# A change to a kernel

A Trainium2 kernel in Tile. Each change is traced through the code before it is run; then its result is given, and at the end why.

## The inputs

From the reference program:

~~~python
D_MODEL = 2048
BATCH = 1
SEQ = 256
DEPTH = 1
M_HEADS = 8
M_QK_DIM = 128
M_V_DIM = 256
M_CHUNK = 64
CONV_K = 4
M_QK = M_HEADS * M_QK_DIM
M_V = M_HEADS * M_V_DIM
D_HEADS = 8
D_QK_DIM = 128
D_V_DIM = 2 * D_QK_DIM
D_Q = D_HEADS * 2 * D_QK_DIM
D_V = D_HEADS * D_V_DIM
Q_BLOCK = 128
D_FF = -(-8 * D_MODEL // 768) * 256
EPS = 1e-6
IN_SIZES = (M_QK, M_QK, M_V, M_V, M_HEADS, M_HEADS, D_Q, D_Q, D_V, D_MODEL, D_MODEL)
N_IN = sum(IN_SIZES)
kernel_name = "hybrid_mlstm_diffattn_gated_block"
_drawn_inputs = setup_inputs
def setup_inputs(seed: int = 0) -> dict:
    key = jax.random.key(seed)
    ks = jax.random.split(key, 24)
    nrm = lambda k, shape, s: jax.random.normal(k, shape, jnp.float32) * s
    L = DEPTH
    f_bias = jnp.linspace(3.0, 6.0, M_HEADS, dtype=jnp.float32)[None, :] + nrm(ks[6], (L, M_HEADS), 0.1)
    return {
        "x": nrm(ks[0], (BATCH, SEQ, D_MODEL), 1.0),
        "attn_norm_w": 1.0 + nrm(ks[1], (L, D_MODEL), 0.02),
        "w_in": nrm(ks[2], (L, D_MODEL, N_IN), D_MODEL ** -0.5),
        "conv_w": nrm(ks[3], (L, CONV_K, 2 * M_QK), CONV_K ** -0.5),
        "conv_b": nrm(ks[4], (L, 2 * M_QK), 0.01),
        "b_igate": nrm(ks[5], (L, M_HEADS), 0.1),
        "b_fgate": f_bias,
        "mlstm_norm_w": 1.0 + nrm(ks[7], (L, M_V), 0.02),
        "lambda_q1": nrm(ks[8], (L, D_QK_DIM), 0.1),
        "lambda_k1": nrm(ks[9], (L, D_QK_DIM), 0.1),
        "lambda_q2": nrm(ks[10], (L, D_QK_DIM), 0.1),
        "lambda_k2": nrm(ks[11], (L, D_QK_DIM), 0.1),
        "diff_norm_w": 1.0 + nrm(ks[12], (L, D_V), 0.02),
        "w_branch_m": nrm(ks[13], (L, M_V, D_MODEL), M_V ** -0.5),
        "w_branch_d": nrm(ks[14], (L, D_V, D_MODEL), D_V ** -0.5),
        "w_out": nrm(ks[15], (L, D_MODEL, D_MODEL), D_MODEL ** -0.5),
        "ffn_norm_w": 1.0 + nrm(ks[16], (L, D_MODEL), 0.02),
        "w_ffn_gate": nrm(ks[17], (L, D_MODEL, D_FF), D_MODEL ** -0.5),
        "w_ffn_up": nrm(ks[18], (L, D_MODEL, D_FF), D_MODEL ** -0.5),
        "w_ffn_down": nrm(ks[19], (L, D_FF, D_MODEL), D_FF ** -0.5),
        "final_norm_w": 1.0 + nrm(ks[20], (D_MODEL,), 0.02),
    }
def setup_inputs(seed=0):
    import zlib
    import numpy as np
    out = dict(_drawn_inputs(seed))
    spreads = {}
    factors = {'attn_norm_w': 2.947,
     'conv_b': 62.071,
     'b_igate': 200.0,
     'mlstm_norm_w': 81.374,
     'lambda_k1': 2.859,
     'diff_norm_w': 64.996,
     'ffn_norm_w': 12.69,
     'final_norm_w': 23.781}
    for name, (base, spread) in spreads.items():
        noise = np.random.default_rng([zlib.crc32(name.encode()), seed]).standard_normal(out[name].shape)
        drawn = base * np.exp(spread * noise) if base else spread * noise
        out[name] = __import__('jax').numpy.asarray(drawn.astype(out[name].dtype))
    for name, factor in factors.items():
        out[name] = (out[name] * factor).astype(out[name].dtype)
    return out
~~~

## The kernel

This version passes the check below. Parts that the changes do not touch are left out, as marked.

~~~python
import math
import concourse.bass as bass
import concourse.tile as tile
from concourse import mybir
from concourse._compat import with_exitstack
from concourse.masks import make_identity
F32 = mybir.dt.float32
F32R = mybir.dt.float32r
I32 = mybir.dt.int32
AF = mybir.ActivationFunctionType
ALU = mybir.AluOpType
AX = mybir.AxisListType
P = 128
S = 256
TT = S // P
D = 2048
NK = D // P
NH = 8
DK = 128
DV = 256
DFF = 5632
CONV_K = 4
EPS = 1e-6
LAM_INIT = 0.8 - 0.6 * math.exp(-0.3 * 0)
NEG = -1.0e30
OFF_MQ, OFF_MK, OFF_MV, OFF_MO = 0, 1024, 2048, 4096
OFF_MI = 6144
OFF_DQ, OFF_DK, OFF_DV = 6160, 8208, 10256
OFF_GM, OFF_GD = 12304, 14352
N_C4 = 23
N_T2 = 9
N_RAW = 4
AHEAD = 4
TURN_OUT, TURN_BACK = 2, 10
ORDER = (
    "mq0 mk0 mo0 mo1 mv0 mv1 mq1 mk1 mo2 mo3 mv2 mv3 gm0 gm1 gm2 gm3 bm0 bm1 bm2 bm3 "
    "dq0 dk0 dv0 dq1 dk1 dv1 dq2 dk2 dv2 dq3 dk3 dv3 gd0 gd1 gd2 gd3 bd0 bd1 bd2 bd3"
)
N_WARM = (6, 2)
SHORT = set()
TURN = {"q0", "k0", "hm1", "hm2", "hm3", "dq", "dk", "hd3", "y", "x1", "g"}
@with_exitstack
def hybrid_block(ctx, tc, x, attn_norm_w, w_in, conv_w, conv_b, b_igate, b_fgate, mlstm_norm_w,
                 lambda_q1, lambda_k1, lambda_q2, lambda_k2, diff_norm_w, w_branch_m, w_branch_d,
                 w_out, ffn_norm_w, w_ffn_gate, w_ffn_up, w_ffn_down, final_norm_w, out):
    nc = tc.nc
    PS = bass.MemoryType.PSUM
    traced0 = len(nc.cur_bb.bb.instructions)
    cp = ctx.enter_context(tc.tile_pool(name="cp", bufs=1))
    wp = ctx.enter_context(tc.tile_pool(name="wp", bufs=5))
    c4p = ctx.enter_context(tc.tile_pool(name="c4p", bufs=N_C4))
    vap = ctx.enter_context(tc.tile_pool(name="vap", bufs=4))
    smp = ctx.enter_context(tc.tile_pool(name="smp", bufs=4))
    drp = ctx.enter_context(tc.tile_pool(name="drp", bufs=3, space=bass.MemoryType.DRAM))
    bankp = ctx.enter_context(tc.tile_pool(name="bankp", bufs=8, space=PS))
    def c4(shape, name, dt=F32):
        return c4p.tile(shape, dt, tag="c4", name=name)
    def c4v(shape, name, dt=F32):
        return vap.tile(shape, dt, tag="va", name=name)
    def small(shape, name, dt=F32, bufs=4):
        return smp.tile(shape, dt, tag=name, name=name, bufs=bufs)
    def t2(shape, name, dt=F32):
        return smp.tile(shape, dt, tag="t2", name=name, bufs=N_T2)
    def bank(name, shape=(P, 512)):
        return bankp.tile(list(shape), F32, tag="bank", name=name)
    def at():
        return bank("ps_at")
    class Side:
        def __init__(self):
            self.active, self.lanes, self.n = [], {}, 0
        def spawn(self, gen):
            t = [0, gen, False]
            self.active.append(t)
            return t
        def across(self, lane, kind, *rest):
            gen = across_task(kind, *rest)
            if kind in TURN and kind not in SHORT:
                self.spawn(gen)
            else:
                self.push(lane, gen)
        def push(self, lane, gen):
            self.lanes.setdefault(lane, []).append(gen)
        def tick(self):
            self.n += 1
            for q in self.lanes.values():
                if q and (not isinstance(q[0], list)):
                    q[0] = self.spawn(q[0])
            for t in list(self.active):
                if t[0] > 0:
                    t[0] -= 1
                    continue
                try:
                    t[0] = next(t[1]) or 0
                except StopIteration:
                    t[2] = True
                    self.active.remove(t)
                    for q in self.lanes.values():
                        if q and q[0] is t:
                            q.pop(0)
        def until(self, cond, what=""):
            while not cond():
                self.tick()
    side = Side()
    class Split:
        def __init__(self, n4, name, sums=()):
            self.hi, self.lo, self.ready, self.name = [None] * n4, [None] * n4, [False] * n4, name
            self.sums, self.shi, self.slo, self.get_tile = sums, {}, {}, c4
        def alloc(self, g):
            self.hi[g] = self.get_tile([P, 4, S], f"{self.name}h{g}", F32R)
            self.lo[g] = self.get_tile([P, 4, S], f"{self.name}l{g}", F32R)
            return self.hi[g], self.lo[g]
        def add_up(self, g, block):
            z = c4([P, 4, 2, P], "sums")
            out = [z[:, i] if len(block(0, 0).shape) == 3 else z[:, i].rearrange("p j (a s) -> p j a s", s=32)
                   for i in range(4)]
            a11, a12, a21, a22 = (block(t, h) for t in range(2) for h in range(2))
            for o, x, y, op in ((out[0], a12, a22, ALU.add), (out[1], a21, a22, ALU.subtract),
                                (out[2], out[0], a21, ALU.subtract), (out[3], a11, out[2], ALU.subtract)):
                nc.vector.tensor_tensor(out=o, in0=x, in1=y, op=op)
            self.shi[g] = c4([P, 4, 2, P], f"{self.name}sh{g}", F32R)
            self.slo[g] = c4([P, 4, 2, P], f"{self.name}sl{g}", F32R)
            nc.scalar.copy(out=self.shi[g], in_=z)
            nc.vector.tensor_tensor(out=self.slo[g], in0=z, in1=self.shi[g].bitcast(F32), op=ALU.subtract)
        def quarter(self, g, what, j):
            if what in ("a", "b", "c", "d"):
                i = "abcd".index(what)
                return self.shi[g][:, i, j], self.slo[g][:, i, j]
            t, h = what
            return self.get(4 * g + 2 * h + j, t)
        def get(self, kt, tt):
            sl = slice(tt * P, (tt + 1) * P)
            return self.hi[kt // 4][:, kt % 4, sl], self.lo[kt // 4][:, kt % 4, sl]
    def three(o, a, b, first, last):
        nc.tensor.matmul(o, lhsT=a[0], rhs=b[0], start=first, stop=False)
        nc.tensor.matmul(o, lhsT=a[0], rhs=b[1], start=False, stop=False)
        nc.tensor.matmul(o, lhsT=a[1], rhs=b[0], start=False, stop=last)
    def transpose_half(src, dst, g, pr, scale_col=None):
        hi, lo = dst.hi[g], dst.lo[g]
        ps = bank("ps_tr", (P, 2, S))
        for j in range(2):
            for tt in range(TT):
                nc.tensor.transpose(ps[:, j, tt * P:(tt + 1) * P], src(tt, 2 * pr + j), ident)
        if scale_col is None:
            h = hi[:, 2 * pr:2 * pr + 2]
            nc.scalar.copy(out=h, in_=ps)
            nc.vector.tensor_tensor(out=lo[:, 2 * pr:2 * pr + 2], in0=ps, in1=h.bitcast(F32),
                                    op=ALU.subtract)
        else:
# ... lines 149 to 151 left out
            for j in range(2):
                k = 2 * pr + j
                nc.vector.scalar_tensor_tensor(out=lo[:, k], in0=ps[:, j], scalar=scale_col(4 * g + k),
                                               in1=hi[:, k].bitcast(F32), op0=ALU.mult, op1=ALU.subtract)
    def across_task(kind, tile, dst, g, scale_col=None, rate=2):
        if kind in SHORT:
            yield from turn_short_task(tile, dst, g, scale_col, rate)
        elif kind in TURN:
            yield from turn_task(tile, dst, g, scale_col, rate)
        else:
            yield from transpose_task(lambda tt, j: tile[:, tt, j * P:(j + 1) * P], dst, g, scale_col)
    def transpose_task(src, dst, g, scale_col=None):
        yield 2
        dst.alloc(g)
        transpose_half(src, dst, g, 0, scale_col)
        yield 2
        transpose_half(src, dst, g, 1, scale_col)
        dst.ready[g] = True
    def turn(src, t, rate=2):
        for n in range(16):
            a, b = n // 4, n % 4
            i = src[32 * a:32 * a + 32].rearrange("p t (k q f) -> p t k q f", q=4, f=32)[:, :, :, b]
            o = t[32 * b:32 * b + 32].rearrange("p k (t q s) -> p t k q s", q=4, s=32)[:, :, :, a]
            nc.vector.transpose(out=o, in_=i)
            if n % rate == rate - 1:
                yield
    def turn_short_task(src, dst, g, scale_col=None, rate=2):
# ... lines 179 to 182 left out
        for k in range(0, 4, 2):
            if scale_col is None:
                nc.scalar.copy(out=hi[:, k:k + 2], in_=t[:, k:k + 2])
                nc.vector.tensor_tensor(out=lo[:, k:k + 2], in0=t[:, k:k + 2], in1=hi[:, k:k + 2].bitcast(F32),
# ... lines 187 to 197 left out
    def turn_task(src, dst, g, scale_col=None, rate=2):
        yield 1
        y = c4([P, 4, 4, TT, 32], "turned")
        for tt in range(TT):
# ... lines 202 to 204 left out
        d = drp.tile([4, 32, 4, 256], F32, tag="d", name="across")
        nc.gpsimd.dma_start(out=d.rearrange("a f b n -> (a f) (b n)"), in_=y.rearrange("p b k t s -> p (b k t s)"))
        del y
        yield TURN_OUT
        t = c4([P, 4, 4 * TT, 32], "across")
        for b in range(4):
            nc.gpsimd.dma_start(out=t[32 * b:32 * b + 32].rearrange("p a u s -> p a (u s)"),
                                in_=d[:, :, b].rearrange("a f n -> f a n"))
        yield TURN_BACK
        hi, lo = dst.alloc(g)
        z = None if scale_col is None else c4([P, 4, S], "scaled")
        for k in range(0, 4, 2):
            def i(k, n):
                return t[:, :, TT * k:TT * (k + n)].rearrange("p a u s -> p u a s")
            def o(x, k, n):
                return x[:, k:k + n].rearrange("p k (t a s) -> p (k t) a s", t=TT, s=32)
# ... lines 221 to 239 left out
    class Product:
        def __init__(self, xt, w, c0, kts, name, done, first_kt=0):
            self.xt, self.done, self.name, self.k0, self.c0, self.kts = xt, done, name, first_kt, c0, kts
            self.w = w.rearrange("(kt p) n -> p kt n", p=P)
            self.groups = [kts[i:i + 4] for i in range(0, len(kts), 4)]
            self.hooks, self.ahead, self.by_token, self.steps = {}, AHEAD, False, {}
    SEVEN = (("P3", (0, 1), None, (0, 1)), ("P1", (0, 0), None, (0, 0)), ("P2", (1, 0), None, "d"),
             ("P4", (1, 0), (1, 1), "a"), ("P5", (1, 1), (0, 1), "b"), ("P6", (0, 1), (1, 0), "c"),
             ("P7", (0, 0), (0, 1), (1, 0)))
    class Op:
        def __init__(self, pair, chunk, raw, half, add, uses, frees):
            self.pair, self.chunk, self.raw, self.half, self.add = pair, chunk, raw, half, add
            self.uses, self.frees, self.added, self.parts = uses, frees, False, None
        def sum_up(self):
            if self.add and not self.added:
                o, x = (feed.raw[g][:, 2 * h:2 * h + 2] for g, h in ((self.raw, self.half), self.add))
                nc.vector.tensor_tensor(out=o, in0=o, in1=x, op=ALU.add)
            self.added = True
        def split(self):
            self.sum_up()
            r = feed.raw[self.raw][:, 2 * self.half:2 * self.half + 2]
            hi = wp.tile([P, 2, 512], F32R, tag="wh", name=f"wh_{self.pair.name}")
            lo = wp.tile([P, 2, 512], F32R, tag="wl", name=f"wl_{self.pair.name}")
# ... lines 263 to 271 left out
    class Pair:
        def __init__(self, xt, wa, ca, wb, cb, chunks, sums, name, post, first_chunk=0):
            self.xt, self.chunks, self.sums, self.name, self.post, self.g0 = xt, chunks, sums, name, post, first_chunk
            self.cols = [(w.rearrange("(kt p) n -> p kt n", p=P), c) for w, c in ((wa, ca), (wb, cb))]
            self.banks, self.finished, self.ahead = {}, {}, AHEAD
# ... lines 277 to 301 left out
        def source(self, raw):
            ch, blk = raw
            w_, c = self.cols[blk]
            return w_[:, 4 * ch:4 * ch + 4, c:c + 512]
# ... lines 306 to 324 left out
        def after(self, b, ticks):
            while b not in self.finished or side.n < self.finished[b] + ticks:
                yield
    def quarters(pair):
        def op(o, i0, i1, op_):
            nc.vector.tensor_tensor(out=o, in0=i0, in1=i1, op=op_)
        ps = pair.banks
        yield from pair.after("P3", 2)
        s3, u, v, x = (t2([P, 512], f"q{i}") for i in range(4))
        nc.scalar.copy(out=s3, in_=ps["P3"])
        yield from pair.after("P6", 2)
        op(u, s3, ps["P6"], ALU.subtract)
        op(v, u, ps["P4"], ALU.add)
        yield
        op(x, v, ps["P5"], ALU.subtract)
        op(u, ps["P5"], u, ALU.subtract)
        for t, c, b, o, op_ in ((0, 0, "P1", s3, ALU.add), (1, 0, "P7", v, ALU.subtract),
                                (0, 1, "P2", u, ALU.add), (1, 1, "P8", x, ALU.add)):
            yield from pair.after(b, 2)
            op(o, ps[b], o, op_)
            yield t, c, o
    class Feed:
        def __init__(self):
            self.groups, self.units, self.nload, self.nsplit = [], [], 0, 0
            self.raw, self.parts, self.part = {}, {}, 0
        def add(self, p):
            if isinstance(p, Pair):
                p.plan(self)
                return
            p.unit0 = len(self.units)
            for g in p.groups:
                self.groups.append((p, g))
                for j in range(0, len(g), 2):
                    self.units.append((p, len(self.groups) - 1, j))
            p.units = list(range(p.unit0, len(self.units)))
        def load(self, hook=None):
# ... lines 361 to 363 left out
            raw = wp.tile([P, 4, 512], F32, tag="wr", name=f"wr_{p.name}", bufs=N_RAW)
# ... lines 365 to 375 left out
        def split(self, step=2):
# ... lines 377 to 382 left out
            if i == 0:
                if p.by_token:
                    hi, lo = c4([P, 2, 512], "wht", F32R), c4([P, 2, 512], "wlt", F32R)
                else:
                    hi = wp.tile([P, 2, 512], F32R, tag="wh", name=f"wh_{p.name}")
                    lo = wp.tile([P, 2, 512], F32R, tag="wl", name=f"wl_{p.name}")
# ... lines 389 to 401 left out
        def split_to(self, u):
            while self.nsplit <= min(u, len(self.units) - 1):
                self.split()
# ... lines 405 to 409 left out
        acc = [bank(f"acc_{p.name}_{tt}") for tt in range(TT)]
# ... lines 411 to 437 left out
    def rsqrt(v, n, name):
        iv = small([P, n], f"rsi{n}", I32)
        nc.vector.tensor_scalar(out=iv, in0=v.bitcast(I32), scalar1=1, scalar2=None,
                                op0=ALU.logical_shift_right)
        hv = small([P, n], f"rsh{n}")
        nc.vector.tensor_scalar(out=hv, in0=v, scalar1=-0.5, scalar2=None, op0=ALU.mult)
        y = small([P, n], f"rsy{n}")
        nc.vector.tensor_scalar(out=y.bitcast(I32), in0=iv, scalar1=-1.0, scalar2=1597463007.0,
                                op0=ALU.mult, op1=ALU.add)
        for i in range(3):
            t = small([P, n], f"rst{n}")
            if n == 1:
                nc.vector.scalar_tensor_tensor(out=t, in0=y, scalar=hv, in1=y, op0=ALU.mult, op1=ALU.mult)
            else:
                nc.vector.tensor_tensor(out=t, in0=y, in1=y, op=ALU.mult)
                nc.vector.tensor_tensor(out=t, in0=t, in1=hv, op=ALU.mult)
            y2 = small([P, n], f"rs_{name}" if i == 2 else f"rsy{n}")
            nc.vector.scalar_tensor_tensor(out=y2, in0=t, scalar=1.5, in1=y, op0=ALU.add, op1=ALU.mult)
            y = y2
        return y
    def mean_sq(ss, n, parts, name):
        v = small([P, n], f"ms_{name}")
        nc.vector.tensor_reduce(out=v, in_=ss, axis=AX.X, op=ALU.add)
        v2 = small([P, n], f"ms2_{name}")
        nc.vector.tensor_scalar(out=v2, in0=v, scalar1=1.0 / parts, scalar2=EPS,
                                op0=ALU.mult, op1=ALU.add)
        return v2
    def square_sum(src, acc):
        junk = t2([P, 512], "junk")
        nc.scalar.activation(out=junk[:, 0:src.shape[-1]], in_=src, func=AF.Square, accum_out=acc)
    allk = list(range(NK))
    XT = Split(4, "xt")
    xs, rs1 = {}, []
    r1 = lambda tt: rs1[0][:, tt:tt + 1]
    x_v = x[0].rearrange("(t p) (c d) -> c p t d", p=P, d=512)
    o_v = out[0].rearrange("(t p) (c d) -> c t p d", p=P, d=512)
    def load_x(c, i, n):
        m = 512 // n
        t = c4([P, TT, m], f"x{c}")
        nc.sync.dma_start(out=t, in_=x_v[c][:, :, i * m:(i + 1) * m])
        xs.setdefault(c, []).append(t)
    def x_cols(c, k):
        n = len(xs[c])
        f = k * P % (512 // n)
        return xs[c][k * n // 4][:, :, f:f + P]
# ... lines 483 to 488 left out
    ident = cp.tile([P, P], F32, name="ident")
# ... lines 490 to 492 left out
    mask_st = cp.tile([P, S], F32, name="mask_st")
    mask_ts = cp.tile([P, P], F32, name="mask_ts")
# ... lines 495 to 500 left out
    nw = cp.tile([P, 80], F32, name="nw")
    cw = cp.tile([P, 64], F32, name="cw")
    attn_col = lambda kt: nw[:, kt:kt + 1]
    ffn_col = lambda kt: nw[:, 16 + kt:17 + kt]
# ... lines 505 to 510 left out
    def warm_up(n):
        wps = bank("ps_warm")
        for _ in range(n):
            nc.tensor.matmul(wps[:, 0:P], lhsT=wz, rhs=wz, start=True, stop=True)
# ... lines 515 to 528 left out
    def x_squares(c):
        for tt in range(TT):
            for i, t in enumerate(xs[c]):
                square_sum(t[:, tt], ssx[:, tt, 2 * c + i:2 * c + i + 1])
    def start_hook(kt):
        def f():
            c, j = kt // 4, kt % 4
            if kt < 2:
                xt_half(0, kt, 1)
                if kt == 0:
                    warm_up(N_WARM[1])
            if c < 3 and j >= 2:
                xt_half(c + 1, j - 2, 2)
            if j == 1 and c > 0:
                x_squares(c - 1)
            if kt == 14:
                feed.split_to(first.unit0 + 8)
                x_squares(3)
                rs1.append(rsqrt(mean_sq(ssx, TT, D, "x"), TT, "x"))
                feed.split_to(first.unit0 + 9)
        return f
    params = []
    def param_task():
        yield 5
        for i, v in enumerate((ffn_norm_w, mlstm_norm_w, diff_norm_w, conv_b)):
            nc.sync.dma_start(out=nwa[16 * (i + 1):16 * (i + 2), :], in_=rows(v[0]))
        nc.sync.dma_start(out=nwb, in_=conv_w[0].rearrange("j (r c) -> (j r) c", c=P))
        yield 8
        ps = bank("ps_nw")
        nc.tensor.transpose(ps[:, 0:80], nwa, ident[0:80, 0:80])
        nc.tensor.transpose(ps[:, 128:192], nwb, ident[0:64, 0:64])
        nc.vector.tensor_copy(out=nw[:, 16:80], in_=ps[:, 16:80])
        nc.vector.tensor_copy(out=cw, in_=ps[:, 128:192])
        params.append(True)
    def tokens_of(acc, name):
        tok = c4([P, TT, 512], f"tok_{name}")
        for tt in range(TT):
            nc.scalar.activation(out=tok[:, tt], in_=acc[tt], func=AF.Identity, scale=r1(tt))
        return tok
    def values_of(acc, hi, lo):
        for tt in range(TT):
            a = acc[tt].rearrange("p (h d) -> p h d", d=DV)
            nc.scalar.activation(out=hi[:, tt, :, 0:DV], in_=a, func=AF.Identity, scale=r1(tt))
            nc.vector.scalar_tensor_tensor(out=lo[:, tt, :, 0:DV], in0=a, scalar=r1(tt),
                                           in1=hi[:, tt, :, 0:DV].bitcast(F32), op0=ALU.mult, op1=ALU.subtract)
    def sigmoid_of(acc, dst):
        for tt in range(TT):
            nc.scalar.activation(out=dst[:, tt], in_=acc[tt], func=AF.Sigmoid, scale=r1(tt))
    gt = {}
    wg_raw = []
    def gates_load():
        raw = c4([P, NK, 16], "wg_raw")
        nc.sync.dma_start(out=raw, in_=w_in[0].rearrange("(kt p) n -> p kt n", p=P)[:, :, OFF_MI:OFF_MI + 16])
        bg = small([NH, 2], "bg", bufs=1)
        nc.sync.dma_start(out=bg[:, 0:1], in_=b_igate.rearrange("o h -> h o"))
        nc.sync.dma_start(out=bg[:, 1:2], in_=b_fgate.rearrange("o h -> h o"))
        wg_raw.extend((raw, bg))
    def gates_task():
        raw, bg = wg_raw
        sel = c4([NH, NH, P], "sel")
        nc.gpsimd.memset(sel, 1.0)
        nc.gpsimd.affine_select(out=sel, in_=sel, compare_op=ALU.is_equal, fill=0.0, base=0,
                                pattern=[[-1, NH], [0, P]], channel_multiplier=1)
        nc.scalar.activation(out=warm, in_=ident[:, 0:1], func=AF.Ln, bias=1.0)
# ... lines 593 to 605 left out
        for tt in range(TT):
# ... lines 607 to 610 left out
        ps = at()
        for kt in allk:
            wk = wgs[kt // 8][:, kt % 8]
            nc.tensor.matmul(ps[:, 0:S], lhsT=wk, rhs=XT.hi[kt // 4][:, kt % 4], start=(kt == 0), stop=False)
# ... lines 615 to 620 left out
        b, A, M, ones = (gb[:, i] for i in range(4))
        nc.gpsimd.memset(ones, 1.0)
        for i, t in enumerate((ig, z)):
            hi_, lo_ = slice(32 * i, 32 * i + NH), slice(64 + 32 * i, 64 + 32 * i + NH)
# ... lines 625 to 639 left out
        nMh = cp.tile([NH, S], F32R, name="nMh")
        nMl = cp.tile([NH, S], F32R, name="nMl")
# ... lines 642 to 649 left out
        At = cp.tile([P, TT, NH], F32, name="At")
        Et = cp.tile([P, TT, NH], F32, name="Et")
# ... lines 652 to 655 left out
    def conv_task(tok, ft0, dst):
# ... lines 657 to 659 left out
        dst.alloc(0)
        if dst.name in TURN:
            t = c4([P, 4, S], "turned")
            yield from turn(tok, t)
        for pr in range(2):
            y = t2([P, 2, S], "cv")
            if dst.name in TURN:
                ps = t[:, 2 * pr:2 * pr + 2]
            else:
# ... lines 669 to 693 left out
    def parts_of(t, h, sl):
        return t.hi[0][:, h, sl], t.lo[0][:, h, sl]
    LOW, HIGH, ALL = slice(0, P), slice(P, S), slice(0, S)
# ... lines 697 to 721 left out
        for tt in range(TT):
# ... lines 723 to 727 left out
        for tt, o in enumerate(os):
            nc.vector.tensor_scalar(out=dn[:, tt, 0:1], in0=o[:, DV:DV + 1], scalar1=-1.0, scalar2=None, op0=ALU.mult)
        for tt, o in enumerate(os):
            nc.vector.tensor_scalar(out=dn[:, tt, 1:2], in0=o[:, DV:DV + 1], scalar1=dn[:, tt, 0:1],
                                    scalar2=Et[:, tt, h:h + 1], op0=ALU.max, op1=ALU.max)
        nc.vector.reciprocal(out=dn[:, :, 1:2], in_=dn[:, :, 1:2])
        for tt, o in enumerate(os):
            nc.vector.tensor_scalar(out=hraw[:, tt, j], in0=o[:, 0:DV], scalar1=dn[:, tt, 1:2], scalar2=None,
                                    op0=ALU.mult)
        yield 2
        for tt in range(TT):
            square_sum(hraw[:, tt, j], ssq[:, 2 * tt + j:2 * tt + j + 1])
    def norm_pair(ssq, name, gain=1.0):
        v = small([P, 4], "nv")
        nc.vector.tensor_scalar(out=v, in0=ssq, scalar1=1.0 / (DV * gain * gain), scalar2=EPS / (gain * gain),
                                op0=ALU.mult, op1=ALU.add)
        return rsqrt(v, 4, f"n{name}")
    hmT = Split(4, "hmT")
    so = {}
    def mlstm_group(g, q, k, va):
        while not (gt and q.ready[0] and k.ready[0]):
            yield
        hraw = c4([P, TT, 2, DV], "hraw")
        ssq = small([P, 4], "ssq")
        ts = []
        for j in range(2):
            ts.append(side.spawn(mlstm_head(2 * g + j, 2 * (g % 2) + j, q, k, va, j, hraw, ssq)))
            yield 3
        while not (all(t[2] for t in ts) and g in so):
            yield
        yield 1
        rs = norm_pair(ssq, "m")
        yield 1
        for tt in range(TT):
            for j in range(2):
                nc.vector.scalar_tensor_tensor(out=hraw[:, tt, j], in0=hraw[:, tt, j],
                                               scalar=rs[:, 2 * tt + j:2 * tt + j + 1],
                                               in1=so[g][:, tt, j * DV:(j + 1) * DV],
                                               op0=ALU.mult, op1=ALU.mult)
            yield
        del so[g]
        yield 2
        side.across("across", f"hm{g}", hraw.rearrange("p t h d -> p t (h d)"), hmT, g, mn_col, 1 if g < 2 else 2)
    qk = {}
    def conv_done(side_name, half):
        def f(acc):
            tok = tokens_of(acc, "cv")
            dst = Split(1, f"{side_name}{half}")
            qk[side_name] = dst
            side.push("conv", conv_task(tok, (0 if side_name == "q" else 8) + 4 * half, dst))
        return f
    def mv_done(g):
        def f(acc):
            hi = vap.tile([P, TT, 2, DV + 2], F32R, tag="va", name="vah")
            lo = vap.tile([P, TT, 2, DV + 2], F32R, tag="va", name="val")
            values_of(acc, hi, lo)
            for tt in range(TT):
                nc.gpsimd.tensor_copy(out=hi[:, tt, :, DV:DV + 2], in_=one0[:, 0])
                nc.gpsimd.tensor_copy(out=lo[:, tt, :, DV:DV + 2], in_=one0[:, 1])
            side.push("groups", mlstm_group(g, qk["q"], qk["k"], (hi, lo)))
        return f
    def mo_done(g):
        def f(acc):
            t = c4([P, TT, 512], "so")
            sigmoid_of(acc, t)
            so[g] = t
        return f
    ys, sgd = [], []
    def gate_done(dst, name):
        def f(acc):
            t = c4([P, TT, 512], name)
            sigmoid_of(acc, t)
            dst.append(t)
        return f
    def bm_done(c):
        def f(acc):
            for tt in range(TT):
                nc.vector.tensor_tensor(out=ys[c][:, tt], in0=acc[tt], in1=ys[c][:, tt], op=ALU.mult)
        return f
    nlam = cp.tile([P, 1], F32, name="nlam")
    def lambda_task():
        lamt = c4([P, 4, DK], "lamt")
        for i, l in enumerate((lambda_q1, lambda_k1, lambda_q2, lambda_k2)):
            nc.sync.dma_start(out=lamt[:, i], in_=l[0].partition_broadcast(P))
        yield 8
        lsum = small([P, 2], "lsum", bufs=1)
        for i in range(2):
            nc.vector.tensor_tensor(out=lamt[:, 2 * i], in0=lamt[:, 2 * i], in1=lamt[:, 2 * i + 1], op=ALU.mult)
            nc.vector.tensor_reduce(out=lsum[:, i:i + 1], in_=lamt[:, 2 * i], axis=AX.X, op=ALU.add)
        yield 1
        lexp = small([P, 2], "lexp", bufs=1)
        nc.scalar.activation(out=lexp, in_=lsum, func=AF.Exp)
        yield 1
        nc.vector.scalar_tensor_tensor(out=nlam, in0=lexp[:, 1:2], scalar=-LAM_INIT, in1=lexp[:, 0:1],
                                       op0=ALU.add, op1=ALU.subtract)
    SCL = DK ** -0.5
    hdT = Split(4, "hdT")
    def diff_head(j, q, k, dv, hd, ssq):
        prs, zss = [], []
        for tt in range(TT):
            n = P * (tt + 1)
            sc = bank("ps_at", (P, 2, S))
            pr = t2([P, 2, S], "pr")
            mx = small([P, 2], "mx")
            for c in range(2):
                three(sc[:, c, 0:n], parts_of(q, 2 * j + c, slice(tt * P, (tt + 1) * P)),
                      parts_of(k, 2 * j + c, slice(0, n)), True, True)
            if tt:
                nc.scalar.copy(out=pr[:, :, 0:P], in_=sc[:, :, 0:P])
            for c in range(2):
                nc.vector.tensor_tensor(out=pr[:, c, n - P:n], in0=sc[:, c, n - P:n], in1=mask_ts, op=ALU.add)
            nc.vector.tensor_reduce(out=mx, in_=pr[:, :, 0:n], axis=AX.X, op=ALU.max)
            nc.vector.tensor_scalar(out=mx, in0=mx, scalar1=-SCL, scalar2=None, op0=ALU.mult)
            yield 1
            zs = small([P, 2], "zs")
            for c in range(2):
                nc.scalar.activation(out=pr[:, c, 0:n], in_=pr[:, c, 0:n], func=AF.Exp, scale=SCL,
                                     bias=mx[:, c:c + 1], accum_out=zs[:, c:c + 1])
            prs.append(pr)
            zss.append(zs)
        yield 1
        for tt in range(TT):
            n = P * (tt + 1)
            pr, zs = prs[tt], zss[tt]
            rz = small([P, 2], "rz")
            nc.vector.reciprocal(out=rz, in_=zs)
            nc.vector.tensor_tensor(out=rz[:, 1:2], in0=rz[:, 1:2], in1=nlam, op=ALU.mult)
            nc.vector.tensor_scalar(out=pr[:, 1, 0:n], in0=pr[:, 1, 0:n], scalar1=rz[:, 1:2], scalar2=None,
                                    op0=ALU.mult)
            nc.vector.scalar_tensor_tensor(out=pr[:, 0, 0:n], in0=pr[:, 0, 0:n], scalar=rz[:, 0:1],
                                           in1=pr[:, 1, 0:n], op0=ALU.mult, op1=ALU.add)
            yield
        yield 4
        psa = bank("ps_aT")
        for tt in range(TT):
            for sb in range(tt + 1):
                o = (tt + sb) * P
                nc.tensor.transpose(psa[:, o:o + P], prs[tt][:, 0, sb * P:(sb + 1) * P], ident)
        ah = t2([P, 384], "ah", F32R)
        al = t2([P, 384], "al", F32R)
        nc.scalar.copy(out=ah, in_=psa[:, 0:384])
        nc.vector.tensor_tensor(out=al, in0=psa[:, 0:384], in1=ah.bitcast(F32), op=ALU.subtract)
        del prs
        yield 4
        for tt in range(TT):
            o = at()
            for sb in range(tt + 1):
                c = (tt + sb) * P
                three(o[:, 0:DV], (ah[:, c:c + P], al[:, c:c + P]), (dv[0][:, sb, j], dv[1][:, sb, j]),
                      sb == 0, sb == tt)
            nc.scalar.copy(out=hd[:, tt, j], in_=o[:, 0:DV])
            yield 1
            square_sum(hd[:, tt, j], ssq[:, 2 * tt + j:2 * tt + j + 1])
    def diff_group(g, q, k, dv):
        while not (q.ready[0] and k.ready[0]):
            yield
        hd = c4([P, TT, 2, DV], "hd")
        ssq = small([P, 4], "ssq")
        ts = []
        for j in range(2):
            ts.append(side.spawn(diff_head(j, q, k, dv, hd, ssq)))
            yield 2
        while not all(t[2] for t in ts):
            yield
        yield 1
        rs = norm_pair(ssq, "d", 1.0 - LAM_INIT)
        yield 1
        for tt in range(TT):
            for j in range(2):
                nc.vector.tensor_scalar(out=hd[:, tt, j], in0=hd[:, tt, j],
                                        scalar1=rs[:, 2 * tt + j:2 * tt + j + 1], scalar2=None, op0=ALU.mult)
        yield 2
        side.across("across", f"hd{g}", hd.rearrange("p t h d -> p t (h d)"), hdT, g, dn_col)
    def feat_done(side_name):
        def f(acc):
            tok = tokens_of(acc, "dqk")
            dst = Split(1, f"d{side_name}")
            qk[side_name] = dst
            side.across("conv", "d" + side_name, tok, dst, 0)
        return f
    def dv_done(g):
        def f(acc):
            hi, lo = c4v([P, TT, 2, DV], "dvh", F32R), c4v([P, TT, 2, DV], "dvl", F32R)
            values_of(acc, hi, lo)
            side.push("groups", diff_group(g, qk["q"], qk["k"], (hi, lo)))
        return f
    yT = Split(4, "yT")
    x1T = Split(4, "x1T", {0})
    x1 = []
    rs2 = []
    ss1 = small([P, TT, 4], "ss1", bufs=1)
    r2 = lambda tt: rs2[0][:, tt:tt + 1]
    def bd_done(c):
        def f(acc):
            s = sgd[c]
            for tt in range(TT):
                nc.vector.tensor_tensor(out=s[:, tt], in0=acc[tt], in1=s[:, tt], op=ALU.mult)
                nc.vector.tensor_tensor(out=s[:, tt], in0=ys[c][:, tt], in1=s[:, tt], op=ALU.add)
            ys[c] = None
            t = c4([P, TT, 512], f"x1_{c}")
            nc.sync.dma_start(out=t, in_=x_v[c])
            x1.append(t)
            side.across("tr", "y" if c < 3 else "ylast", s, yT, c, None, 2 if c < 3 else 4)
        return f
    def wo_done(c):
        def f(acc):
            t = x1[c]
            for tt in range(TT):
                nc.vector.tensor_tensor(out=t[:, tt], in0=acc[tt], in1=t[:, tt], op=ALU.add)
            side.across("tr", "x1" if c < 3 else "x1last", t, x1T, c, ffn_col, 2 if c < 3 else 4)
            side.push("sq", wo_squares(c))
        return f
    def wo_squares(c):
        yield 4
        for tt in range(TT):
            square_sum(x1[c][:, tt], ss1[:, tt, c:c + 1])
            yield
        if c == 3:
            yield 1
            rs2.append(rsqrt(mean_sq(ss1, TT, D, "x1"), TT, "x1"))
    parts = [(0, 4), (4, 8), (8, 11)]
    def gate_up_post(gT, i):
        def task(pair):
            g = c4([P, TT, 512], "g")
            for got in quarters(pair):
                if got is None:
                    yield
                    continue
                t, c, q = got
                yield
                if c == 0:
                    nc.scalar.activation(out=g[:, t], in_=q, func=AF.Silu, scale=r2(t))
                else:
                    nc.vector.scalar_tensor_tensor(out=g[:, t], in0=q, scalar=r2(t), in1=g[:, t],
                                                   op0=ALU.mult, op1=ALU.mult)
            side.across("tr", "g" if i < 2 or len(gT.hi) > 3 else "glast", g, gT, i, None, 4)
        return task
    ss2 = small([P, TT, 4], "ss2", bufs=1)
    fw = []
    def load_fw():
        for i in range(2):
            t = c4([P, 2, 512], f"fw{i}")
            nc.sync.dma_start(out=t.rearrange("p a b -> p (a b)"),
                              in_=final_norm_w[1024 * i:1024 * (i + 1)].partition_broadcast(P))
            fw.append(t)
    def fd_done(c, last):
        def f(acc):
            for tt in range(TT):
                nc.vector.tensor_tensor(out=x1[c][:, tt], in0=acc[tt], in1=x1[c][:, tt], op=ALU.add)
            if last:
                side.push("fin", final_squares(c))
        return f
    def down_post(c, last):
        def task(pair):
            for got in quarters(pair):
                if got is None:
                    yield
                    continue
                t, j, q = got
                nc.vector.tensor_tensor(out=x1[c + j][:, t], in0=x1[c + j][:, t], in1=q, op=ALU.add)
            if last:
                for j in range(2):
                    side.push("fin", final_squares(c + j))
        return task
    def weigh(c, tt):
        nc.vector.tensor_tensor(out=x1[c][:, tt], in0=x1[c][:, tt], in1=fw[c // 2][:, c % 2], op=ALU.mult)
    def final_squares(c):
        yield 1
        for tt in range(TT):
            square_sum(x1[c][:, tt], ss2[:, tt, c:c + 1])
            yield
            weigh(c, tt)
            yield
        if c == 2:
            for tt in range(TT):
                s = small([P, 1], f"s3_{tt}", bufs=1)
                nc.vector.tensor_reduce(out=s, in_=ss2[:, tt, 0:3], axis=AX.X, op=ALU.add)
                nc.vector.tensor_scalar(out=s, in0=s, scalar1=1.0 / D, scalar2=EPS, op0=ALU.mult, op1=ALU.add)
                s3.append(s)
    s3 = []
    def final_done(acc, tt):
        t = x1[3][:, tt]
        side.until(lambda: len(s3) == TT)
        nc.vector.tensor_tensor(out=t, in0=acc[tt], in1=t, op=ALU.add)
        sq = small([P, 1], f"sq_{tt}", bufs=1)
        square_sum(t, sq)
        sd, v, hv, r0, h, r = (small([P, 1], f"f{i}") for i in range(6))
        nc.scalar.activation(out=sd, in_=sq, func=AF.Sqrt, scale=1.0 / D, bias=s3[tt])
        nc.vector.tensor_scalar(out=v, in0=sq, scalar1=1.0 / D, scalar2=s3[tt], op0=ALU.mult, op1=ALU.add)
        nc.vector.tensor_scalar(out=hv, in0=v, scalar1=-0.5, scalar2=None, op0=ALU.mult)
        nc.vector.reciprocal(out=r0, in_=sd)
        nc.vector.scalar_tensor_tensor(out=h, in0=r0, scalar=hv, in1=r0, op0=ALU.mult, op1=ALU.mult)
        nc.vector.scalar_tensor_tensor(out=r, in0=h, scalar=1.5, in1=r0, op0=ALU.add, op1=ALU.mult)
        for c in range(4):
            o = x1[c][:, tt]
            if c == 3:
                nc.vector.scalar_tensor_tensor(out=o, in0=o, scalar=r, in1=fw[1][:, 1], op0=ALU.mult, op1=ALU.mult)
            elif c == 2:
                nc.scalar.activation(out=o, in_=o, func=AF.Identity, scale=r)
            else:
                nc.vector.tensor_scalar(out=o, in0=o, scalar1=r, scalar2=None, op0=ALU.mult)
            nc.sync.dma_start(out=o_v[c][tt], in_=o)
    w = w_in[0]
    prods = []
    def add(xt, wt, c0, kts, name, done, first_kt=0):
        p = Product(xt, wt, c0, kts, name, done, first_kt)
        prods.append(p)
        return p
    def add_named(name):
        kind, i = name[:2], int(name[2:])
        if kind in ("mq", "mk"):
            return add(XT, w, (OFF_MQ if kind == "mq" else OFF_MK) + 512 * i, allk, name, conv_done(kind[1], i))
        if kind == "bm":
            return add(hmT, w_branch_m[0], 512 * i, allk, name, bm_done(i))
        if kind == "bd":
            return add(hdT, w_branch_d[0], 512 * i, allk, name, bd_done(i))
        off, done = {
            "mv": (OFF_MV, mv_done(i)), "mo": (OFF_MO, mo_done(i)), "gm": (OFF_GM, gate_done(ys, f"y{i}")),
            "dq": (OFF_DQ, feat_done("q")), "dk": (OFF_DK, feat_done("k")), "dv": (OFF_DV, dv_done(i)),
            "gd": (OFF_GD, gate_done(sgd, f"sgd{i}")),
        }[kind]
        return add(XT, w, off + 512 * i, allk, name, done)
    for name in ORDER.split():
        add_named(name)
    first = prods[0]
    first.ahead, first.steps = 0, {0: 1, 4: 2, 8: 2}
    first.hooks = {kt: start_hook(kt) for kt in allk}
    for c in range(4):
        add(yT, w_out[0], 512 * c, allk, f"wo{c}", wo_done(c))
    for pi, (f0, f1) in enumerate(parts):
        gT = Split(f1 - f0, f"gT{pi}", {0})
        gT.get_tile = lambda shape, name, dt: (c4v if int(name[-1]) >= 2 else c4)(shape, name, dt)
        last = pi == len(parts) - 1
        for f_ in range(f0, f1):
            prods.append(Pair(x1T, w_ffn_gate[0], 512 * f_, w_ffn_up[0], 512 * f_, list(range(4)), {0}, f"fgu{f_}",
                              gate_up_post(gT, f_ - f0)))
        for c in (0,) if last else (0, 2):
            prods.append(Pair(gT, w_ffn_down[0], 512 * c, w_ffn_down[0], 512 * (c + 1), list(range(f0, f1)), {f0},
                              f"fd{pi}{c}", down_post(c, last), f0))
        for c in (2, 3) if last else ():
            p = add(gT, w_ffn_down[0], 512 * c, list(range(4 * f0, 4 * f1)), f"fd{pi}{c}", fd_done(c, last), 4 * f0)
    p.by_token, p.done, p.start = True, final_done, lambda: None
    for p in prods:
        feed.add(p)
    warm_up(N_WARM[0])
# ... lines 1073 to 1081 left out
    one0 = cp.tile([P, 2, 2, 2], F32, name="one0")
    nc.gpsimd.memset(one0[:, 0], 1.0)
    nc.gpsimd.memset(one0[:, 1], 0.0)
    for p in prods:
        if p is first:
            side.push("param", param_task())
        if p.name == "mk0":
            gates_load()
            side.push("conv", gates_task())
        if p.name == "bm0":
            side.push("param", lambda_task())
        if p.name == "fd20":
            load_fw()
        run(p)
    last_on = {}
    for i in nc.cur_bb.bb.instructions[traced0:]:
        before = last_on.get(i.engine)
        if before is not None:
            tc.add_manual_dep(i, before.name,
# ... lines 1101 to 1103 left out
_INS = ['x', 'attn_norm_w', 'w_in', 'conv_w', 'conv_b', 'b_igate', 'b_fgate', 'mlstm_norm_w',
        'lambda_q1', 'lambda_k1', 'lambda_q2', 'lambda_k2', 'diff_norm_w', 'w_branch_m', 'w_branch_d',
        'w_out', 'ffn_norm_w', 'w_ffn_gate', 'w_ffn_up', 'w_ffn_down', 'final_norm_w']
_OUTS = [((1, 256, 2048), 'float32')]
def kernel(**inputs):
    import numpy as _np
    import concourse.bacc as _bacc
    import concourse.tile as _tile
    from concourse import mybir as _mybir
    from concourse.bass_utils import run_bass_kernel_spmd as _run
    nc = _bacc.Bacc("TRN2", target_bir_lowering=False, num_devices=1)
    arrays, args = {}, []
    for name in _INS:
        a = _np.ascontiguousarray(inputs[name])
        arrays[f"in_{name}_dram"] = a
        args.append(nc.dram_tensor(f"in_{name}_dram", a.shape, _mybir.dt.from_np(a.dtype), kind="ExternalInput").ap())
    for i, (shape, dtype) in enumerate(_OUTS):
        dt = _mybir.dt.from_np(_np.dtype(dtype))
        args.append(nc.dram_tensor(f"out_{i}_dram", shape, dt, kind="ExternalOutput").ap())
    with _tile.TileContext(nc) as tc:
        hybrid_block(tc, *args)
    r = _run(nc, [arrays], core_ids=[0])
    got = tuple(r.results[0][f"out_{i}_dram"] for i in range(len(_OUTS)))
    return got[0]
~~~

## The check

Each version is built for the chip and then run in the instruction-level simulator with its race detector on. The run must end, and the outputs must be finite and agree with the reference within bounds. A version can fail by a data race, a semaphore race, a deadlock, NaN or inf, wrong values, a read of memory that it has not written, or a refusal by the build. The simulator fills memory that was never written with NaN and refuses most reads of bytes that still belong to an earlier tile. Tile gives a tile its slot at its first write; tiles of one tag take their slots in the order in which the code first writes them, while other ready work may be reordered; a deadlock over slots is found when the kernel is built. The race detector takes semaphore waits and drains, with what follows from them, as order. Queue order serves between TensorE's matmuls and transposes, except in the row-tile case below; on another engine it does not order a compute instruction's write after an earlier compute instruction's read, whatever the distance. It also counts as data races, when nothing orders them, two engines on one PSUM bank and 32-partition quadrant, reads included; two matmuls from different row tiles of one tiling mode into one bank and quadrant; and two Pool instructions in which different Q7 cores both read or both write the same 16 partitions, the cores being counted from each operand's start partition. A wait on an engine's compute instruction covers its earlier compute instructions. Most reads of SBUF or PSUM bytes last written under another tensor's name are refused, padding included.

## Change 1, to the kernel above

~~~diff
--- before.py
+++ after.py
@@ -33,12 +33,12 @@
 AHEAD = 4
 TURN_OUT, TURN_BACK = 2, 10
 ORDER = (
-    "mq0 mk0 mo0 mo1 mv0 mv1 mq1 mk1 mo2 mo3 mv2 mv3 gm0 gm1 gm2 gm3 bm0 bm1 bm2 bm3 "
-    "dq0 dk0 dv0 dq1 dk1 dv1 dq2 dk2 dv2 dq3 dk3 dv3 gd0 gd1 gd2 gd3 bd0 bd1 bd2 bd3"
+    "mq0 mk0 mo0 mo1 mv0 mv1 mq1 mk1 mo2 mo3 mv2 mv3 gm0 gm1 gm2 gm3 bm0 bm2 "
+    "dq0 dk0 dv0 dq1 dk1 dv1 dq2 dk2 dv2 dq3 dk3 dv3 gd0 gd1 gd2 gd3 bd0 bd2"
 )
 N_WARM = (6, 2)
 SHORT = set()
-TURN = {"q0", "k0", "hm1", "hm2", "hm3", "dq", "dk", "hd3", "y", "x1", "g"}
+TURN = {"q0", "k0", "hm0", "hm1", "hm2", "hm3", "dq", "dk", "hd0", "hd1", "hd2", "hd3", "y", "x1", "g"}
 @with_exitstack
 def hybrid_block(ctx, tc, x, attn_norm_w, w_in, conv_w, conv_b, b_igate, b_fgate, mlstm_norm_w,
                  lambda_q1, lambda_k1, lambda_q2, lambda_k2, diff_norm_w, w_branch_m, w_branch_d,
@@ -742,7 +742,7 @@
         nc.vector.tensor_scalar(out=v, in0=ssq, scalar1=1.0 / (DV * gain * gain), scalar2=EPS / (gain * gain),
                                 op0=ALU.mult, op1=ALU.add)
         return rsqrt(v, 4, f"n{name}")
-    hmT = Split(4, "hmT")
+    hmT = Split(4, "hmT", {0})
     so = {}
     def mlstm_group(g, q, k, va):
         while not (gt and q.ready[0] and k.ready[0]):
@@ -799,11 +799,15 @@
             sigmoid_of(acc, t)
             dst.append(t)
         return f
-    def bm_done(c):
-        def f(acc):
-            for tt in range(TT):
-                nc.vector.tensor_tensor(out=ys[c][:, tt], in0=acc[tt], in1=ys[c][:, tt], op=ALU.mult)
-        return f
+    def bm_post(c):
+        def task(pair):
+            for got in quarters(pair):
+                if got is None:
+                    yield
+                    continue
+                t, j, q = got
+                nc.vector.tensor_tensor(out=ys[c + j][:, t], in0=q, in1=ys[c + j][:, t], op=ALU.mult)
+        return task
     nlam = cp.tile([P, 1], F32, name="nlam")
     def lambda_task():
         lamt = c4([P, 4, DK], "lamt")
@@ -821,7 +825,7 @@
         nc.vector.scalar_tensor_tensor(out=nlam, in0=lexp[:, 1:2], scalar=-LAM_INIT, in1=lexp[:, 0:1],
                                        op0=ALU.add, op1=ALU.subtract)
     SCL = DK ** -0.5
-    hdT = Split(4, "hdT")
+    hdT = Split(4, "hdT", {0})
     def diff_head(j, q, k, dv, hd, ssq):
         prs, zss = [], []
         for tt in range(TT):
@@ -911,32 +915,43 @@
             values_of(acc, hi, lo)
             side.push("groups", diff_group(g, qk["q"], qk["k"], (hi, lo)))
         return f
-    yT = Split(4, "yT")
+    yT = Split(4, "yT", {0})
     x1T = Split(4, "x1T", {0})
     x1 = []
     rs2 = []
     ss1 = small([P, TT, 4], "ss1", bufs=1)
     r2 = lambda tt: rs2[0][:, tt:tt + 1]
-    def bd_done(c):
-        def f(acc):
-            s = sgd[c]
-            for tt in range(TT):
-                nc.vector.tensor_tensor(out=s[:, tt], in0=acc[tt], in1=s[:, tt], op=ALU.mult)
-                nc.vector.tensor_tensor(out=s[:, tt], in0=ys[c][:, tt], in1=s[:, tt], op=ALU.add)
-            ys[c] = None
-            t = c4([P, TT, 512], f"x1_{c}")
-            nc.sync.dma_start(out=t, in_=x_v[c])
-            x1.append(t)
-            side.across("tr", "y" if c < 3 else "ylast", s, yT, c, None, 2 if c < 3 else 4)
-        return f
-    def wo_done(c):
-        def f(acc):
-            t = x1[c]
-            for tt in range(TT):
-                nc.vector.tensor_tensor(out=t[:, tt], in0=acc[tt], in1=t[:, tt], op=ALU.add)
-            side.across("tr", "x1" if c < 3 else "x1last", t, x1T, c, ffn_col, 2 if c < 3 else 4)
-            side.push("sq", wo_squares(c))
-        return f
+    def bd_post(c):
+        def task(pair):
+            for j in range(2):
+                t = c4([P, TT, 512], f"x1_{c + j}")
+                nc.sync.dma_start(out=t, in_=x_v[c + j])
+                x1.append(t)
+            for got in quarters(pair):
+                if got is None:
+                    yield
+                    continue
+                t, j, q = got
+                s = sgd[c + j]
+                nc.vector.tensor_tensor(out=s[:, t], in0=q, in1=s[:, t], op=ALU.mult)
+                nc.vector.tensor_tensor(out=s[:, t], in0=ys[c + j][:, t], in1=s[:, t], op=ALU.add)
+                if t == 1:
+                    ys[c + j] = None
+                    side.across("tr", "y" if c == 0 else "ylast", s, yT, c + j)
+        return task
+    def wo_post(c):
+        def task(pair):
+            for got in quarters(pair):
+                if got is None:
+                    yield
+                    continue
+                t, j, q = got
+                x_ = x1[c + j]
+                nc.vector.tensor_tensor(out=x_[:, t], in0=q, in1=x_[:, t], op=ALU.add)
+                if t == 1:
+                    side.across("tr", "x1" if c == 0 else "x1last", x_, x1T, c + j, ffn_col)
+                    side.push("sq", wo_squares(c + j))
+        return task
     def wo_squares(c):
         yield 4
         for tt in range(TT):
@@ -1037,10 +1052,10 @@
         kind, i = name[:2], int(name[2:])
         if kind in ("mq", "mk"):
             return add(XT, w, (OFF_MQ if kind == "mq" else OFF_MK) + 512 * i, allk, name, conv_done(kind[1], i))
-        if kind == "bm":
-            return add(hmT, w_branch_m[0], 512 * i, allk, name, bm_done(i))
-        if kind == "bd":
-            return add(hdT, w_branch_d[0], 512 * i, allk, name, bd_done(i))
+        if kind in ("bm", "bd"):
+            xt, w_, post = (hmT, w_branch_m, bm_post) if kind == "bm" else (hdT, w_branch_d, bd_post)
+            prods.append(Pair(xt, w_[0], 512 * i, w_[0], 512 * (i + 1), list(range(4)), {0}, name, post(i)))
+            return prods[-1]
         off, done = {
             "mv": (OFF_MV, mv_done(i)), "mo": (OFF_MO, mo_done(i)), "gm": (OFF_GM, gate_done(ys, f"y{i}")),
             "dq": (OFF_DQ, feat_done("q")), "dk": (OFF_DK, feat_done("k")), "dv": (OFF_DV, dv_done(i)),
@@ -1052,8 +1067,8 @@
     first = prods[0]
     first.ahead, first.steps = 0, {0: 1, 4: 2, 8: 2}
     first.hooks = {kt: start_hook(kt) for kt in allk}
-    for c in range(4):
-        add(yT, w_out[0], 512 * c, allk, f"wo{c}", wo_done(c))
+    for c in (0, 2):
+        prods.append(Pair(yT, w_out[0], 512 * c, w_out[0], 512 * (c + 1), list(range(4)), {0}, f"wo{c}", wo_post(c)))
     for pi, (f0, f1) in enumerate(parts):
         gT = Split(f1 - f0, f"gT{pi}", {0})
         gT.get_tile = lambda shape, name, dt: (c4v if int(name[-1]) >= 2 else c4)(shape, name, dt)
~~~

### Trace

1. The diff, in order.
 - `ORDER`: bm1, bm3, bd1 and bd3 go; bm0, bm2, bd0 and bd2 each cover two column chunks.
 - `TURN`: hm0 and hd0 to hd2 now go through `turn_task`, which uses c4 tiles "turned", "across", "scaled" and DRAM tag d.
 - `hmT`, `hdT`, `yT` get `sums={0}`: tiles z, shi[0], slo[0] of tag c4.
 - `bm_done`, `bd_done`, `wo_done` become posts over `quarters`: t2 tiles and PSUM banks P1 to P8.
 - `bd_post` loads two x1 tiles at its start.
 - `add_named` and the wo loop build `Pair`s. `N_C4 = 23`, `N_T2 = 9` and the eight banks are unchanged.

2. Does group 0 of each Split reach code that can make sums? `transpose_task` prints no call of `add_up`. "hm0", "hd0" and "y" (c == 0) are in `TURN`, so group 0 goes to `turn_task`, as `x1T`'s does. "ylast" and "x1last" go to `transpose_task` only for groups 2 and 3, which are outside `{0}`. The tail of `turn_task` is left out; `x1T` already uses it with both sums and a `scale_col`. No fault follows from the printed lines.

3. Values of the posts. `quarters` yields (0,0), (1,0), (0,1), (1,1) as (t, c). In `bd_post`, at t == 1 both token halves of `s` for that j are written, so `side.across` gets a whole tile. `ys[c + j]` is dropped only after its last read. `x1.append` runs for 0, 1 and then 2, 3, so `x1[c + j]` matches its index. `bm_post` multiplies by `ys`, which the gm products filled before. The operands are SBUF t2 tiles and c4 tiles on VectorE, all fp32 and legal. The values close.

4. Does `wo_squares` still feed `rs2` in time? Lane "sq" receives c = 0, 1, 2, 3 in order, and c == 3 appends `rs2`. `gate_up_post` reads it after "P3" and "P6" of fgu0. The tick spacing sits in `run`, which is left out, so the margin cannot be formed. All four x1T groups are needed by fgu0, which favours the order.

5. How long does a c4 slot stay taken? A tile holds its slot from its first write to its last accessor. At the end, `tc.add_manual_dep(i, before.name,` is set up per engine from `last_on`, with the rest left out; as printed it ties each instruction to the previous one on its engine. A first write that finds no free slot therefore holds up its engine's later work, weight splits included. A release that depends on such later work never comes.

6. Count in gd3, before the change. XT hi and lo are 8, `ys` 4, sgd0 to sgd2 3, hdT groups 0 to 2 6: 21. Group 3 of the attention is still on its way (hd, "turned", "across" or hi and lo), at least one tile: 22 of 23. XT group 0 frees after kt 3 of gd3, so the old version has just enough room.

7. The same point after the change. hdT also holds shi[0] and slo[0] until bd2 has read them, because the two bd pairs both use `sums` chunk 0. That makes 23 before any tile of group 3, and 24 or more with one. Is this already certain failure? TensorE may go on with weights split ahead (`AHEAD = 4`) and free XT groups 0 and 1, so at this point the excess might only stall. The question stays open here.

8. Count in bd2, where the excess may be larger. Live, if no chunk of hdT has been freed yet: hdT hi and lo 8, its sums 2, ys2 and ys3 2, sgd2 and sgd3 2, x1 0 to 3 4 (if the bd2 post starts with its pair, as the "P3" wait in `quarters` suggests): 18. yT group 0 needs hi, lo, shi, slo: 22. yT group 1 needs hi and lo: 24, and "across" or z comes on top while they are made. In the old bd3 the list was hdT 8, ys 1, sgd 1, x1 3, yT groups 0 and 1 4: 17, plus yT group 2 in flight at about 4, or 21. If no chunk of hdT were freed by then, the new form would outgrow 23 where the old one had two to spare. hdT's chunks free only as bd2 consumes them, and bd2 needs weight splits on the engines held up by yT's first writes.

9. Earlier phase, mlstm groups. Around mk1 and mo2: XT 8, q0 and k0 hi and lo 4, q1 and k1 4, so1 1, hraw 1, hmT group 0 hi and lo 2 and now shi and slo 2: 22. so2 and so3 may come on top. The two added tiles live from hm0 to the end of bm2. The exact interleaving depends on `mlstm_head` and `run`, both left out, but this place too is at the limit.

10. PSUM. A Pair names P1 to P8, and `bankp` has eight banks. In bm0 and bd0 the last group's heads or transposes (`at()`, `ps_aT`) may still want banks while chunk 0 of the pair fills seven; the passing version's Pairs run where no attention or mlstm head is left. The Trainium skill states that the partition has 8 banks of 2 KiB, so no ninth exists. Where the last heads fall against bd0 is set by left-out lines, so this remains possible, and it has the same kind of end: TensorE waits for a bank whose release lies behind it.

11. Races and unwritten memory: Tile orders all new conflicting accesses; each `quarters` tile is written before its yield; the x1 DMA precedes the wo add. These close.

12. Weighing. Values, order and operand rules close. The c4 count likely goes above 23 by the printed lifetimes in gd3 and again in bd2, and the mlstm phase is at the limit, with nothing in the diff that frees slots early or adds any. Bank pressure points the same way. Only run-ahead in left-out lines could rescue it. The forecast is a slot deadlock found at build.

Verdict before the run: it deadlocks (chance of passing: 20 in 100).

### Result

The version deadlocked.

~~~text
DeadlockException: Deadlock detected!
Tile hmTh3_3436 (needed by I-3441, InstTensorCopy from kernel.py::227) is waiting for a slot of tag 'c4' of pool 'c4p' (bufs=23); all of that tag's slots are held by across_3326, hmTh0_2091, hmTh1_2476, hmTh2_3079, hmTl0_2092, hmTl1_2477, hmTl2_3080, hmTsh0_2146, hmTsl0_2147, lamt_3412, scaled_3438, xth0_142, xth1_193, xth2_257, xth3_326, xtl0_143, xtl1_194, xtl2_258, xtl3_327, y0_2828, y1_3042, y2_3248, y3_3397.
Tile wr_bm0_3535 (needed by I-3536, InstDMACopy from kernel.py::366) is waiting for a slot of tag 'wr' of pool 'wp' (bufs=4); all of that tag's slots are held by wr_bm0_3273, wr_bm0_3367, wr_bm0_3427, wr_bm0_3491.
If the tiles on a line above must be live at the same time, raise bufs= for their tag or give some of them another tag.
  line 1138, in kernel: with _tile.TileContext(nc) as tc:
~~~

## Trying a fix

The message fills tag c4 exactly: 8 XT tiles, y0 to y3, hi and lo of `hmT` groups 0 to 2 (6), hmTsh0 and hmTsl0, across, scaled and lamt make 23, and hmTh3 has no slot. Its partner hmTl3 makes the need 25. Without the two sum tiles the same list needs 23. The second line, wr_bm0, is likely a consequence: splits wait on the stalled engines. The setting line is `hmT = Split(4, "hmT", {0})`. The repair must find two slots without evicting live data. The four "va" slots fit: [P, 4, S] is 4096 bytes, below the value tile's 4128, and group 3's heads have finished. `hdT` and `yT` have the same slip, so their groups 2 and 3 move too. "hd1" and "hd2" add turning tiles although only group 0 has sums, so these two names are withdrawn.

~~~diff
--- before.py
+++ after.py
@@ -39,5 +39,5 @@
 N_WARM = (6, 2)
 SHORT = set()
-TURN = {"q0", "k0", "hm0", "hm1", "hm2", "hm3", "dq", "dk", "hd0", "hd1", "hd2", "hd3", "y", "x1", "g"}
+TURN = {"q0", "k0", "hm0", "hm1", "hm2", "hm3", "dq", "dk", "hd0", "hd3", "y", "x1", "g"}
 @with_exitstack
 def hybrid_block(ctx, tc, x, attn_norm_w, w_in, conv_w, conv_b, b_igate, b_fgate, mlstm_norm_w,
@@ -743,5 +743,8 @@
                                 op0=ALU.mult, op1=ALU.add)
         return rsqrt(v, 4, f"n{name}")
+    def late_in_va(shape, name, dt):
+        return (c4v if int(name[-1]) >= 2 else c4)(shape, name, dt)
     hmT = Split(4, "hmT", {0})
+    hmT.get_tile = late_in_va
     so = {}
     def mlstm_group(g, q, k, va):
@@ -827,4 +830,5 @@
     SCL = DK ** -0.5
     hdT = Split(4, "hdT", {0})
+    hdT.get_tile = late_in_va
     def diff_head(j, q, k, dv, hd, ssq):
         prs, zss = [], []
@@ -917,4 +921,5 @@
         return f
     yT = Split(4, "yT", {0})
+    yT.get_tile = late_in_va
     x1T = Split(4, "x1T", {0})
     x1 = []
~~~

At the reported point c4 now holds 21 of 23, and no pool grows. In "va", group 2's hi and lo join at most the value tiles of group 3, and group 3 follows once those are released, so four slots suffice; `yT` follows `hdT`. The risk is the stretch around dq3, where the sums of `hdT` still add two c4 tiles before group 2 exists, and PSUM banks in bm0 and bd0. Tick spacing in left-out lines decides both. Chance of passing: 62 in 100.

The patched version deadlocked.

~~~text
DeadlockException: Deadlock detected!
Tile turned_6281 (needed by I-6282, InstStreamTranspose from kernel.py::202) is waiting for a slot of tag 'c4' of pool 'c4p' (bufs=23); all of that tag's slots are held by across_6119, dqh0_6277, dql0_6278, hdTh0_5262, hdTh1_5722, hdTl0_5263, hdTl1_5723, hdTsh0_5316, hdTsl0_5317, hd_5840, tok_dqk_6221, xth0_142, xth1_193, xth2_257, xth3_326, xtl0_143, xtl1_194, xtl2_258, xtl3_327, y0_2828, y1_3042, y2_3248, y3_3397.
Tile wr_gd0_6357 (needed by I-6358, InstDMACopy from kernel.py::372) is waiting for a slot of tag 'wr' of pool 'wp' (bufs=4); all of that tag's slots are held by wr_dv3_6154, wr_gd0_6205, wr_gd0_6269, wr_gd0_6318.
If the tiles on a line above must be live at the same time, raise bufs= for their tag or give some of them another tag.
  line 1143, in kernel: with _tile.TileContext(nc) as tc:
~~~

### A second try, on top of the first

The first fault is gone: hmTh3 no longer waits, and the stretch that the forecast named now shows. The new c4 line holds 8 XT tiles, y0 to y3, `hdT` groups 0 and 1 (4), hdTsh0 and hdTsl0, hd, dqh0 and dql0, across and tok_dqk: 23, and turned_6281 is the 24th. The hi and lo of the next query half and the turning of the next key half overlap group 2's hd. `hdT = Split(4, "hdT", {0})` adds the two sum tiles that tip it. The wr_gd0 line is likely a consequence. y0 to y3 are idle from `bm_post` to `bd_post`, whereas XT is read throughout. The repair parks them in DRAM tiles of their own tag, and `bd_post` fetches each at its first quarter. That frees four c4 slots across the attention phase.

~~~diff
--- before.py
+++ after.py
@@ -811,4 +811,8 @@
                 t, j, q = got
                 nc.vector.tensor_tensor(out=ys[c + j][:, t], in0=q, in1=ys[c + j][:, t], op=ALU.mult)
+                if t == 1:
+                    parked = drp.tile([P, TT, 512], F32, tag="parked", name=f"parked{c + j}", bufs=4)
+                    nc.gpsimd.dma_start(out=parked, in_=ys[c + j])
+                    ys[c + j] = parked
         return task
     nlam = cp.tile([P, 1], F32, name="nlam")
@@ -939,4 +943,8 @@
                 t, j, q = got
                 s = sgd[c + j]
+                if t == 0:
+                    back = c4([P, TT, 512], f"yb{c + j}")
+                    nc.gpsimd.dma_start(out=back, in_=ys[c + j])
+                    ys[c + j] = back
                 nc.vector.tensor_tensor(out=s[:, t], in0=q, in1=s[:, t], op=ALU.mult)
                 nc.vector.tensor_tensor(out=s[:, t], in0=ys[c + j][:, t], in1=s[:, t], op=ALU.add)
~~~

At the reported point c4 holds 19 plus the turning tile, so 20 of 23. The copies keep shape and values, and Tile orders the store after the multiply and the load after the store. SBUF does not grow. The new risks are the two `yT` groups turned during bd2, counted at about 21, the eight banks when bd0 meets late attention heads, and the acceptance of a whole DRAM tile as a DMA operand. The count has room, the banks remain unknown. Chance of passing: 70 in 100.

The patched version passed the check.

The build now ends and the outputs agree, so the slot shortage is cured for the check; the patched version was not run on a chip. It gives up turning for `"hd1"` and `"hd2"` and adds a DRAM round trip for `ys`. No run tested the `hdT` and `yT` redirections or the `TURN` edit alone. That the waiting raw weights are a consequence, and that the held `hd` is group 2's, rests on left-out lines.

## Why change 1 failed

A tile waits at its first write until a slot of its tag is free; that rule comes from the check's text and the message. Before the change neither `hmT` nor `hdT` had sum tiles. Without them the tiles named at bm0, with hi and lo of group 3, need exactly 23 slots; the two sum tiles make that 25.

The second fault follows the same rule. The sums of `hdT` group 0 live from its turning until bd2 has read them, so they are held through every later query and key product. There XT and the four `ys` tiles are also live, and each feature half needs its own turning and split tiles. Moving late groups to the value slots did not relieve this stretch enough; parking `ys` did. A parked tile is stored after its last multiply and fetched before its next read, so it needs no c4 slot in between.

On a chip. The build stops while the instructions are being ordered, so no program exists and nothing reaches a chip.

The trace in hindsight. The outcome was called rightly, the first place was not. Step 5's slot mechanism and step 9's "The two added tiles live from hm0 to the end of bm2" hold the cause, but step 9 puts the squeeze "Around mk1 and mo2". The build passed that stretch and stopped with group 3 of `hmT` at bm0, where the four `ys` tiles, which that sum omits, are held.

Step 12 rests on "in gd3 and again in bd2". Step 7 names the right tiles, the sums of `hdT`, yet the first try's run met them earlier, while the last key half was being turned and raw weights of gd0 were being loaded. Step 8's supposed excess in bd2 was not met alone: the patched version keeps the bd and wo pairs and their sums, but places groups 2 and 3 of `hdT` and `yT` in the value slots and fetches `ys` late.

Step 10's bank doubt is settled for the patched version, which keeps the pairs at bm0 and bd0 and builds. Steps 2, 4, 9 and 10 leaned on left-out lines.

To carry over. When a change adds tiles that live until a later product's last read, count every live tile of that tag at each stretch between their first write and their last read, including temporaries and small tasks such as `lamt`. The building of the operand's last group is one such stretch; the second fault came before it. Tiles that sit idle through such a stretch are good candidates to move.
